# A change to a kernel

A Trainium2 kernel in Tile. Each change is traced through the code before it is run; then its result is given, and at the end why.

## The inputs

From the reference program:

~~~python
D_MODEL = 1024
BATCH = 1
SEQ = 256
DEPTH = 2
N_HEADS = 8
KV_HEADS = 2
GROUP = N_HEADS // KV_HEADS
HEAD_DIM = 64
Q_DIM = N_HEADS * HEAD_DIM
KV_DIM = KV_HEADS * HEAD_DIM
WINDOW = 128
BLOCK = 128
NUM_BUCKETS = 32
MAX_DISTANCE = 128
CONV_DIM = 512
CONV_WIDTH = 31
N_BRANCHES = 2
GATE_DIM = N_BRANCHES * D_MODEL
IN_DIM = Q_DIM + 2 * KV_DIM + 2 * CONV_DIM + GATE_DIM
D_FF = 2816
PLE_DIM = 256
NEG_INF = -1e9
kernel_name = "hybrid_gated_swa_conformer_encoder"
_drawn_inputs = setup_inputs
def setup_inputs(seed: int = 0) -> dict:
    key = jax.random.key(seed)
    ks = jax.random.split(key, 26)
    f32 = jnp.float32
    def w(k, shape, fan_in):
        return jax.random.normal(k, shape, f32) * (fan_in ** -0.5)
    def gain(k, shape):
        return 1.0 + 0.02 * jax.random.normal(k, shape, f32)
    L, D = DEPTH, D_MODEL
    return {
        "x": jax.random.normal(ks[0], (BATCH, SEQ, D), f32),
        "p": jax.random.normal(ks[1], (DEPTH, BATCH, SEQ, PLE_DIM), f32),
        "rel_bias": 0.1 * jax.random.normal(ks[2], (NUM_BUCKETS, N_HEADS), f32),
        "norm_ffn1": gain(ks[3], (L, D)),
        "w_ffn1_in": w(ks[4], (L, D, 2 * D_FF), D),
        "w_ffn1_out": w(ks[5], (L, D_FF, D), D_FF),
        "norm_mix": gain(ks[6], (L, D)),
        "w_in": w(ks[7], (L, D, IN_DIM), D),
        "q_norm": gain(ks[8], (L, HEAD_DIM)),
        "k_norm": gain(ks[9], (L, HEAD_DIM)),
        "sink": 0.5 * jax.random.normal(ks[10], (L, N_HEADS), f32),
        "conv_w": w(ks[11], (L, CONV_WIDTH, CONV_DIM), CONV_WIDTH),
        "conv_b": 0.02 * jax.random.normal(ks[12], (L, CONV_DIM), f32),
        "conv_ln_g": gain(ks[13], (L, CONV_DIM)),
        "conv_ln_b": 0.02 * jax.random.normal(ks[14], (L, CONV_DIM), f32),
        "w_attn_out": w(ks[15], (L, Q_DIM, D), Q_DIM),
        "w_conv_out": w(ks[16], (L, CONV_DIM, D), CONV_DIM),
        "w_o": w(ks[17], (L, D, D), D),
        "norm_ffn2": gain(ks[18], (L, D)),
        "w_ffn2_in": w(ks[19], (L, D, 2 * D_FF), D),
        "w_ffn2_out": w(ks[20], (L, D_FF, D), D_FF),
        "norm_pe": gain(ks[21], (L, D)),
        "w_pe_gate": w(ks[22], (L, D, D), D),
        "w_pe_proj": w(ks[23], (L, PLE_DIM, D), PLE_DIM),
    }
def setup_inputs(seed=0):
    import zlib
    import numpy as np
    out = dict(_drawn_inputs(seed))
    spreads = {}
    factors = {'rel_bias': 8.0,
     'norm_ffn1': 5.686,
     'norm_mix': 6.101,
     'q_norm': 8.0,
     'k_norm': 8.0,
     'sink': 8.0,
     'conv_b': 14.215,
     'conv_ln_g': 18.909,
     'conv_ln_b': 24.563,
     'norm_ffn2': 6.232,
     'norm_pe': 64.0}
    for name, (base, spread) in spreads.items():
        noise = np.random.default_rng([zlib.crc32(name.encode()), seed]).standard_normal(out[name].shape)
        drawn = base * np.exp(spread * noise) if base else spread * noise
        out[name] = __import__('jax').numpy.asarray(drawn.astype(out[name].dtype))
    for name, factor in factors.items():
        out[name] = (out[name] * factor).astype(out[name].dtype)
    return out
~~~

## The kernel

This version passes the check below. Parts that the changes do not touch are left out, as marked.

~~~python
import math
from contextlib import ExitStack
import concourse.bass as bass
import concourse.tile as tile
from concourse import mybir
from concourse.masks import make_identity
from concourse._compat import with_exitstack
F32 = mybir.dt.float32
F32R = mybir.dt.float32r
AF = mybir.ActivationFunctionType
ALU = mybir.AluOpType
AX = mybir.AxisListType
P = 128
T = 256
D = 1024
KD = D // P
L = 2
FF = 2816
KF = FF // P
HD = 64
QD = 512
CD = 512
KC = CD // P
TAPS = 31
PAD = TAPS // 2
GROUP = 4
NH = 8
PLE = 256
NREL = 512
# ... lines 30 to 35 stand in the diff
        self.nc, self.raw_pool, self.w_pool = nc, raw_pool, w_pool
        self.units, self.specs = [], []
        self.raw, self.ready, self.held, self.hooks = {}, {}, {}, []
        self.next_load = self.next_prep = self.next_get = 0
    def unit(self, k, n, sources):
        self.units.append((k, n, sources))
        return len(self.units) - 1
    def spec(self, k, n, pieces):
        self.specs.append((k, n, pieces, False))
    def raw_spec(self, unit, k, c0, n):
        self.specs.append((k, n, [(unit, 0, c0, 0, n)], True))
# ... lines 47 to 49 left out
    def load_upto(self, u):
        while self.next_load <= min(u, self.limit(), len(self.units) - 1):
# ... lines 52 to 54 left out
            for place, src in sources:
                self.nc.sync.dma_start(place(v), src)
            self.raw[self.next_load] = v
            self.next_load += 1
    def prep_upto(self, i):
        nc = self.nc
        while self.next_prep <= min(i, len(self.specs) - 1):
            k, n, pieces, as_is = self.specs[self.next_prep]
            for u, *_ in pieces:
                self.load_upto(u + RAW_BUFS - 2)
                if u >= self.next_load:
                    return
            if as_is:
                ((u, k0, s0, _, w),) = pieces
                self.ready[self.next_prep] = self.raw[u][:, k0 : k0 + k, s0 : s0 + w]
                self.next_prep += 1
                continue
            hi = self.w_pool.tile([P, KD * P], F32R, name="w_hi")
            lo = self.w_pool.tile([P, KD * P], F32R, name="w_lo")
            hv = hi[:, : k * n].rearrange("p (k n) -> p k n", n=n)
            lv = lo[:, : k * n].rearrange("p (k n) -> p k n", n=n)
            for u, k0, s0, d0, w in pieces:
                src = self.raw[u][:, k0 : k0 + k, s0 : s0 + w]
                nc.scalar.copy(out=hv[:, :, d0 : d0 + w], in_=src)
                nc.vector.tensor_tensor(
                    out=lv[:, :, d0 : d0 + w],
                    in0=src,
                    in1=hv[:, :, d0 : d0 + w].bitcast(F32),
                    op=ALU.subtract,
                )
            self.ready[self.next_prep] = (hv, lv)
            self.next_prep += 1
    def later(self, n, fn):
        self.hooks.append((self.next_get + n - 1, fn))
    def finish(self):
        for _, fn in self.hooks:
            fn()
        self.hooks = []
    def get(self):
        i = self.next_get
        due = [fn for at, fn in self.hooks if at <= i]
        self.hooks = [h for h in self.hooks if h[0] > i]
        for fn in due:
            fn()
        self.prep_upto(i + LOOK)
        self.next_get += 1
        return self.ready.pop(i)
@with_exitstack
def encoder_kernel(ctx: ExitStack, tc: tile.TileContext, a: dict, out: bass.AP):
    nc = tc.nc
    PS = bass.MemoryType.PSUM
    const = ctx.enter_context(tc.tile_pool(name="const", bufs=1))
    raw_pool = ctx.enter_context(tc.tile_pool(name="raw_pool", bufs=RAW_BUFS))
    w_pool = ctx.enter_context(tc.tile_pool(name="w_pool", bufs=W_BUFS))
    xp = ctx.enter_context(tc.tile_pool(name="xp", bufs=1))
    tmp = ctx.enter_context(tc.tile_pool(name="tmp", bufs=2))
    dram = ctx.enter_context(tc.tile_pool(name="dram", bufs=1, space=bass.MemoryType.DRAM))
    mmp = ctx.enter_context(tc.tile_pool(name="mmp", bufs=4, space=PS))
    atp = ctx.enter_context(tc.tile_pool(name="atp", bufs=2, space=PS))
    def mm_tile(name):
        return mmp.tile([P, 512], F32, name=name, tag="mm")
    def at_tile(name):
        return atp.tile([P, 1024], F32, name=name, tag="at")
    ident = const.tile([P, P], F32, name="ident")
    make_identity(nc, ident)
    x_ld = raw_pool.tile([P, 2, D], F32, name="x_ld", tag="raw")
    xv = a["x"][0].rearrange("(t p) d -> p t d", p=P)
    for i in range(4):
        s = slice(i * 256, (i + 1) * 256)
# ... lines 124 to 139 stand in the diff
        for name in rows:
            n = 1 if name in ("q_norm", "k_norm") else a[name].shape[1] // P
            col[name] = (c0 + r0, n)
            r0 += L * n
        ps = mm_tile("ps_par")
        nc.tensor.transpose(ps[:, :r0], tile_[:r0, :], ident[:r0, :r0])
# ... lines 146 to 152 stand in the diff
    def cols_unit(w, k, c0, n):
        return ws.unit(k, n, [(whole, w[: k * P, c0 : c0 + n].rearrange("(k p) n -> p k n", p=P))])
    def ffn_specs(w_in, w_out, quick=False):
        for j in range(KF // 2):
            if quick and j == 0:
                for c in range(2):
                    for c0 in (0, FF):
                        u = cols_unit(w_in, KD, c0 + c * P, P)
                        ws.spec(KD, P, [(u, 0, 0, 0, P)])
# ... lines 162 to 164 left out
            for c in range(2):
                ws.spec(KD, P, [(ug, 0, c * P, 0, P)])
                ws.spec(KD, P, [(uu, 0, c * P, 0, P)])
        for f in range(KD // 2):
            us = [
                ws.unit(n, 256, [(whole, w_out[k0 * P : (k0 + n) * P, f * 256 : (f + 1) * 256].rearrange("(k p) n -> p k n", p=P))])
                for k0, n in KGROUPS
            ]
            for c in range(2):
                for u, (_, n) in zip(us, KGROUPS):
                    ws.spec(n, P, [(u, 0, c * P, 0, P)])
    KGROUPS = [(0, 8), (8, 7), (15, 7)]
# ... lines 177 to 188 stand in the diff
        uq0 = cols_unit(w, KD, 0, 256)
# ... lines 190 to 195 stand in the diff
            for c in range(2):
                ws.spec(KD, P, [(u, 0, c * P, 0, P)])
        w = a["w_attn_out"][l]
        for j in range(2):
            src = w[:, j * 512 : (j + 1) * 512].rearrange("(v c p) n -> v p c n", v=2, p=HD)
            u = ws.unit(KC, 512, [
                (lambda v: v[0:HD], src[0]),
                (lambda v: v[HD : 2 * HD], src[1]),
            ])
            for c in range(2):
                ws.raw_spec(u, KC, c * 256, 256)
        w = a["w_conv_out"][l]
        for j in range(2):
            u = cols_unit(w, KC, j * 512, 512)
            for c in range(2):
                ws.raw_spec(u, KC, c * 256, 256)
        w = a["w_o"][l]
        for j in range(4):
            u = cols_unit(w, KD, j * 256, 256)
            for c in range(2):
                ws.spec(KD, P, [(u, 0, c * P, 0, P)])
# ... lines 217 to 235 left out
    for h in range(2):
        nc.gpsimd.memset(head_sel[h * HD : (h + 1) * HD, h : h + 1], 1.0 / HD)
# ... lines 238 to 241 left out
    def pcol(name, l, k):
        c0, n = col[name]
        return par[:, c0 + l * n + k : c0 + l * n + k + 1]
    def mm3(ps, w, x, first=True, last=True, k0=0, x_k0=0, n_k=None, cols=slice(0, P)):
        (wh, wl), (xh, xl) = w, x
        n_k = wh.shape[1] if n_k is None else n_k
        for k in range(n_k):
            kx = x_k0 + k
            f, e = first and k == 0, last and k == n_k - 1
# ... lines 251 to 256 stand in the diff
            xp.tile([P, KD, T], F32R, name=name + "h", tag=tag + "h"),
            xp.tile([P, KD, T], F32R, name=name + "l", tag=tag + "l"),
# ... lines 259 to 265 stand in the diff
            fn()
            if i == 0:
                flush()
        pending.append(evac)
    def rsqrt_of(ps, eps, name, **kw):
        sd = tmp.tile([P, T], F32, name="sd", bufs=1)
        nc.scalar.activation(out=sd, in_=ps, func=AF.Sqrt, bias=eps)
        r = tmp.tile([P, T], F32, name=name, **kw)
        nc.vector.reciprocal(out=r, in_=sd)
        return r
    def newton(r, v, n):
        t = tmp.tile([P, n], F32, name="nwt", tag=f"nwt{n}")
        nc.vector.tensor_tensor(out=t, in0=r, in1=r, op=ALU.mult)
# ... lines 279 to 284 stand in the diff
        def add(self, src):
            if self.acc is None:
                self.acc = tmp.tile([P, T], F32, name="sq_acc")
                nc.scalar.activation(out=self.acc, in_=src, func=AF.Square)
                return
            sq = tmp.tile([P, T], F32, name="sq")
# ... lines 291 to 296 stand in the diff
            ps = mm_tile("ps_stat")
            nc.tensor.matmul(ps[:, :T], ones_d, self.acc, start=True, stop=True)
            if tokens:
                for t in range(2):
                    nc.tensor.matmul(
# ... lines 302 to 307 stand in the diff
                sd = tmp.tile([P, 4], F32, name="sd_tok")
                nc.scalar.activation(out=sd, in_=m, func=AF.Sqrt, bias=eps6)
                self.r_tok = tmp.tile([P, 4], F32, name="r_tok")
                nc.vector.reciprocal(out=self.r_tok, in_=sd)
                self.eps_tok = tmp.tile([P, 4], F32, name="eps_tok")
                nc.vector.tensor_scalar(
                    out=self.eps_tok, in0=m, scalar1=1e-6, scalar2=1e-6, op0=ALU.add, op1=ALU.mult
                )
    def emit_x(k, gain, xn, stat):
        src = x32[:, k, :]
        nc.scalar.activation(out=xn[0][:, k, :], in_=src, func=AF.Copy, scale=gain)
        nc.vector.scalar_tensor_tensor(
            out=xn[1][:, k, :], in0=src, scalar=gain, in1=xn[0][:, k, :].bitcast(F32),
            op0=ALU.mult, op1=ALU.subtract,
        )
        stat.add(src)
    def bcast(r, n):
        return r.unsqueeze(1).broadcast_to([P, n, T])
    def split(dst, src, c=None):
# ... lines 327 to 367 stand in the diff
        rows, cw_ld, onehot, rb = late.pop("ld")
        place_params(rows, rows_late, n_par)
        cw = const.tile([P, L, TAPS, KC], F32, name="cw")
        for l in range(L):
            ps = mm_tile("ps_cw")
            nc.tensor.transpose(ps[:, : TAPS * KC], cw_ld[:, l, :], ident[: TAPS * KC, : TAPS * KC])
            nc.scalar.copy(out=cw[:, l].rearrange("p t c -> p (t c)"), in_=ps[:, : TAPS * KC])
        late["cw"] = cw
        kg = const.tile([P, L], F32, name="kg")
        cq, ck = col["q_norm"][0], col["k_norm"][0]
        nc.vector.scalar_tensor_tensor(
            out=kg, in0=par[:, cq : cq + L], scalar=HD ** -0.5, in1=par[:, ck : ck + L], op0=ALU.mult, op1=ALU.mult
        )
        late["kg"] = kg
        ps = mm_tile("ps_rb")
        nc.tensor.matmul(ps[:NH, :], rb, onehot, start=True, stop=True)
# ... lines 384 to 390 left out
        nc.scalar.dma_start(bias, skew)
        late["bias"] = bias
    def ffn(hp, l, x_in, stat_in, gain_name, xn, stat, hooks):
        h = (
            hp.tile([P, KF, T], F32R, name="h_hi"),
# ... lines 396 to 413 stand in the diff
                nc.vector.scalar_tensor_tensor(
                    out=x32[:, f, :], in0=ps[:, :T], scalar=0.5, in1=x32[:, f, :], op0=ALU.mult, op1=ALU.add
                )
                emit_x(f, pcol(gain_name, l, f), xn, stat)
            group(
                [
                    lambda i=i, k0=k0: mm3(ps[:, :T], ws.get(), h, first=i == 0, last=i == 2, x_k0=k0)
                    for i, (k0, n) in enumerate(KGROUPS)
                ],
                evac,
# ... lines 424 to 430 left out
        flush()
    def mix(l, u, st, xn, stat):
        cw, kg, bias, sink = (late[n] for n in ("cw", "kg", "bias", "sink"))
        with tc.tile_pool(name="mix_pool", bufs=1) as mp:
            cpad = mp.tile([P, KC, T + 2 * PAD], F32, name="cpad")
# ... lines 436 to 445 stand in the diff
                if t == 0:
                    nc.vector.tensor_scalar(
                        out=y[:, i, :], in0=src, scalar1=w, scalar2=pcol("conv_b", l, i), op0=ALU.mult, op1=ALU.add
                    )
                else:
                    nc.vector.scalar_tensor_tensor(
# ... lines 452 to 471 stand in the diff
            def keys_values():
                ps = at_tile("ps_kv").rearrange("p (t n) -> p t n", t=2)
                def half(i):
                    wh, wl = ws.get()
                    for t in range(2):
                        ts = slice(t * P, (t + 1) * P)
                        for k in range(KC):
                            kx = i * KC + k
# ... lines 480 to 483 left out
                def evac():
                    ms = tmp.tile([P, 4], F32, name="ms_k")
                    for t in range(2):
                        for h in range(2):
                            junk = tmp.tile([P, HD], F32, name="junk")
                            nc.scalar.activation(
                                out=junk, in_=ps[:, t, h * HD : (h + 1) * HD], func=AF.Square, scale=HD ** -0.5,
                                accum_out=ms[:, 2 * t + h : 2 * t + h + 1],
                            )
                        nc.scalar.activation(
                            out=vt[:, t, :], in_=ps[:, t, P : 2 * P], func=AF.Copy,
                            scale=st.r_tok[:, 2 * t : 2 * t + 1],
                        )
                    rk = tmp.tile([P, 4], F32, name="rk")
                    for t in range(2):
                        nc.scalar.activation(
                            out=rk[:, 2 * t : 2 * t + 2], in_=ms[:, 2 * t : 2 * t + 2], func=AF.Sqrt,
                            bias=st.eps_tok[:, 2 * t : 2 * t + 1],
                        )
                    nc.vector.reciprocal(out=rk, in_=rk)
                    vk = tmp.tile([P, 4], F32, name="vk")
                    for t in range(2):
                        nc.vector.tensor_scalar(out=vk[:, 2*t:2*t+2], in0=ms[:, 2*t:2*t+2], scalar1=st.eps_tok[:, 2 * t : 2 * t + 1], scalar2=None, op0=ALU.add)
                    newton(rk, vk, 4)
                    for t in range(2):
                        for h in range(2):
                            s = slice(h * HD, (h + 1) * HD)
                            nc.scalar.activation(
# ... lines 512 to 518 stand in the diff
                        nc.tensor.transpose(pt[:, t * P : (t + 1) * P], kn[:, t, :], ident)
# ... lines 520 to 526 stand in the diff
                ps = mm_tile("ps_q")
                def evac():
                    nc.scalar.copy(out=qT[:, c, :], in_=ps[:, :T])
                    nc.scalar.activation(out=sqq[:, c, :], in_=ps[:, :T], func=AF.Square)
# ... lines 531 to 537 stand in the diff
                for t in range(2):
                    for c in range(GROUP):
                        i = (t * GROUP + c) * 2
                        nc.tensor.matmul(
                            ps[:, i : i + 2], sqq[:, c, t * P : (t + 1) * P], head_sel, start=True, stop=True
                        )
                for t in range(2):
                    s = slice(8 * t, 8 * t + 8)
                    nc.scalar.activation(
                        out=rq[:, s], in_=ps[:, s], func=AF.Sqrt, bias=st.eps_tok[:, 2 * t : 2 * t + 1]
                    )
                nc.vector.reciprocal(out=rq, in_=rq)
                vq = tmp.tile([P, 16], F32, name="vq")
                for t in range(2):
                    s = slice(8 * t, 8 * t + 8)
                    nc.vector.tensor_scalar(out=vq[:, s], in0=ps[:, s], scalar1=st.eps_tok[:, 2 * t : 2 * t + 1], scalar2=None, op0=ALU.add)
# ... lines 554 to 557 left out
            def scores(qb, v):
                ps = at_tile("ps_s").rearrange("p (c k) -> p c k", c=GROUP)
                s = mp.tile([P, GROUP, T], F32, name="s", tag="s", bufs=2)
                for c in range(GROUP):
                    nc.tensor.matmul(
                        ps[:, c, :],
                        qT[v * HD : (v + 1) * HD, c, qb * P : (qb + 1) * P],
                        kT[v * HD : (v + 1) * HD, :],
                        start=True, stop=True,
                    )
                off = P - qb * P
                nm = tmp.tile([P, GROUP], F32, name="nm")
                for c in range(GROUP):
                    i = (qb * GROUP + c) * 2 + v
                    hd = l * NH + v * GROUP + c
                    nc.scalar.activation(out=s[:, c, :], in_=ps[:, c, :], func=AF.Copy, scale=rq[:, i : i + 1])
                    nc.vector.tensor_tensor_reduce(
                        out=s[:, c, :], in0=s[:, c, :], in1=bias[:, v * GROUP + c, off : off + T],
                        scale=1.0, scalar=sink[:, hd : hd + 1], op0=ALU.add, op1=ALU.max,
                        accum_out=nm[:, c : c + 1],
                    )
                nc.vector.tensor_scalar(out=nm, in0=nm, scalar1=-1.0, scalar2=None, op0=ALU.mult)
                den = tmp.tile([P, GROUP], F32, name="den")
                for c in range(GROUP):
                    nc.scalar.activation(
                        out=s[:, c, :], in_=s[:, c, :], func=AF.Exp, bias=nm[:, c : c + 1],
                        accum_out=den[:, c : c + 1],
                    )
                hs = slice(l * NH + v * GROUP, l * NH + (v + 1) * GROUP)
                es = tmp.tile([P, GROUP], F32, name="es")
                nc.vector.tensor_tensor(out=es, in0=nm, in1=sink[:, hs], op=ALU.add)
                nc.scalar.activation(out=es, in_=es, func=AF.Exp)
# ... lines 590 to 596 stand in the diff
                ps = at_tile("ps_pt").rearrange("p (b c q) -> p b c q", b=2, c=GROUP)
                for b in range(2):
                    for c in range(GROUP):
                        nc.tensor.transpose(ps[:, b, c, :], s[:, c, b * P : (b + 1) * P], ident)
                pT = mp.tile([P, 2, GROUP * P], F32, name="pTs", tag="pTs", bufs=2)
                nc.scalar.copy(out=pT, in_=ps.rearrange("p b c q -> p b (c q)"))
                sc[qb, v] = pT
            def gather(qb, v):
                pT = sc.pop((qb, v))
                if v == 0:
                    o_ps[qb] = mm_tile("ps_o")
                for b in range(2):
                    nc.tensor.matmul(
                        o_ps[qb][v * HD : (v + 1) * HD, :],
                        vt[:, b, v * HD : (v + 1) * HD], pT[:, b, :],
                        start=b == 0, stop=b == 1,
                    )
# ... lines 614 to 627 stand in the diff
                def evac():
                    nc.vector.tensor_tensor(out=g[:, i, :], in0=ps[:, :T], in1=st.r, op=ALU.mult)
# ... lines 630 to 641 stand in the diff
            def products(ps, x):
                w = ws.get()
                for c in range(2):
                    for k in range(KC):
                        nc.tensor.matmul(
                            ps[:, c * T : (c + 1) * T], w[:, k, c * P : (c + 1) * P], x[:, k, :],
                            start=k == 0, stop=k == KC - 1,
                        )
            def attn_out(f):
                ps = mm_tile("ps_ao")
                def evac():
                    gs = g[:, f : f + 2, :]
                    nc.vector.tensor_tensor(out=gs, in0=ps.rearrange("p (c t) -> p c t", c=2), in1=gs, op=ALU.mult)
                group([lambda: products(ps, o)], evac)
            def ln_mean():
                ps = mm_tile("ps_mu")
                for i in range(KC):
                    nc.tensor.matmul(ps[:, :T], ones_c, y[:, i, :], start=i == 0, stop=i == KC - 1)
                for i in range(0, KC, 2):
                    nc.vector.tensor_tensor(
                        out=y[:, i : i + 2, :], in0=y[:, i : i + 2, :], in1=bcast(ps[:, :T], 2), op=ALU.subtract
                    )
                    nc.scalar.activation(out=sqq[:, i : i + 2, :], in_=y[:, i : i + 2, :], func=AF.Square)
            def ln_scale():
                ps = mm_tile("ps_var")
                for i in range(KC):
                    nc.tensor.matmul(ps[:, :T], ones_c, sqq[:, i, :], start=i == 0, stop=i == KC - 1)
                rs = rsqrt_of(ps[:, :T], eps5, "rs", bufs=1)
                for i in range(KC):
                    nc.vector.tensor_tensor(out=y[:, i, :], in0=y[:, i, :], in1=rs, op=ALU.mult)
                    nc.scalar.activation(
# ... lines 673 to 685 stand in the diff
                    mp.tile([P, KC, T], F32R, name=f"ym_h{i}", tag="s", bufs=2),
                    mp.tile([P, KC, T], F32R, name=f"ym_l{i}", tag="pTs", bufs=2),
                )
                for i in range(2)
            ]
            def conv_out(f):
                ps = mm_tile("ps_co")
                def evac():
                    gs = g[:, KD + f : KD + f + 2, :]
                    nc.vector.tensor_tensor(out=gs, in0=ps.rearrange("p (c t) -> p c t", c=2), in1=gs, op=ALU.mult)
                    nc.vector.tensor_tensor(out=gs, in0=gs, in1=g[:, f : f + 2, :], op=ALU.add)
                    yh, yl = ym[f // KC]
                    split((yh[:, f % KC : f % KC + 2, :], yl[:, f % KC : f % KC + 2, :]), gs)
                group([lambda: products(ps, y)], evac)
# ... lines 700 to 702 left out
            def mix_out(f):
                ps = mm_tile("ps_wo")
                def evac():
                    nc.vector.tensor_tensor(out=x32[:, f, :], in0=ps[:, :T], in1=x32[:, f, :], op=ALU.add)
                    emit_x(f, pcol("norm_ffn2", l, f), xn, stat)
                def both():
                    w = ws.get()
                    for i in range(2):
                        mm3(ps[:, :T], w, ym[i], first=i == 0, last=i == 1, k0=i * KC, n_k=KC)
                group([both], evac)
            for f in range(KD):
                mix_out(f)
            flush()
# ... lines 716 to 721 stand in the diff
                sg = tmp.tile([P, T], F32, name="sg")
# ... lines 723 to 749 stand in the diff
            ws.finish()
# ... lines 751 to 757 stand in the diff
        pT = (hp.tile([P, 2, T], F32R, name="pT_h"), hp.tile([P, 2, T], F32R, name="pT_l"))
        ps = mm_tile("ps_pt")
        for e in range(2):
            for t in range(2):
                nc.tensor.transpose(
                    ps[:, e * T + t * P : e * T + (t + 1) * P], p_ld[:, t, e * P : (e + 1) * P], ident
# ... lines 764 to 766 left out
    st = r_cur
    for l in range(L):
        with tc.tile_pool(name="ffn1_pool", bufs=1) as hp:
            hooks = {1: lambda: late_loads(hp), 5: lambda: late_tables(hp)} if l == 0 else {}
            xn, stat = new_x("xa", f"xm{l}"), Stat()
            ffn(hp, l, x_cur, st, "norm_mix", xn, stat, hooks)
        x_cur, st = xn, stat.finish(2, tokens=True)
        xn, stat = new_x("xa", f"xf{l}"), Stat()
        mix(l, x_cur, st, xn, stat)
        x_cur, st = xn, stat.finish(2)
        with tc.tile_pool(name="ffn2_pool", bufs=1) as hp:
            xe = (hp.tile([P, KD, T], F32R, name="xe_h"), hp.tile([P, KD, T], F32R, name="xe_l"))
            stat = Stat()
            ffn(hp, l, x_cur, st, "norm_pe", xe, stat, {0: lambda: embed_load(l, hp), 4: lambda: embed_input(hp)})
            x_cur, st = xe, stat.finish(4)
            xn, stat = (new_x("xa", f"xn{l}") if l + 1 < L else None), Stat()
            embed(l, x_cur, st, xn, stat)
            x_cur, st = xn, stat.finish(2)
# ... lines 785 to 794 left out
_INS = [
    "x", "p", "rel_bias", "norm_ffn1", "w_ffn1_in", "w_ffn1_out", "norm_mix", "w_in", "q_norm", "k_norm",
    "sink", "conv_w", "conv_b", "conv_ln_g", "conv_ln_b", "w_attn_out", "w_conv_out", "w_o",
    "norm_ffn2", "w_ffn2_in", "w_ffn2_out", "norm_pe", "w_pe_gate", "w_pe_proj",
]
def kernel(**inputs):
# ... lines 801 to 803 left out
    nc = bacc.Bacc("TRN2", target_bir_lowering=False, num_devices=1)
    arrays, args = {}, {}
    for name in _INS + ["onehot"]:
        v = rel_onehot() if name == "onehot" else np.ascontiguousarray(inputs[name])
# ... lines 808 to 814 stand in the diff
~~~

## The check

Each version is built for the chip and then run in the instruction-level simulator with its race detector on. The run must end, and the outputs must be finite and agree with the reference within bounds. A version can fail by a data race, a semaphore race, a deadlock, NaN or inf, wrong values, a read of memory that it has not written, or a refusal by the build. The simulator fills memory that was never written with NaN and refuses most reads of bytes that still belong to an earlier tile. Tile gives a tile its slot at its first write; tiles of one tag take their slots in the order in which the code first writes them, while other ready work may be reordered; a deadlock over slots is found when the kernel is built.

## Change 1, to the kernel above

~~~diff
--- before.py
+++ after.py
@@ -30,6 +30,7 @@
 NEG = -1e9
 LOOK = 5
 RAW_BUFS = 4
+BACKGROUND = 1000
 W_BUFS = 6
 class Weights:
     def __init__(self, nc, raw_pool, w_pool):
@@ -124,16 +125,16 @@
         nc.sync.dma_start(x_ld[:, :, s], xv[:, :, s])
     col = {}
     par = const.tile([P, 96], F32, name="par")
-    def load_params(tile_, rows):
+    def load_params(tile_, rows, load):
         r0 = 0
         for name in rows:
             if name in ("q_norm", "k_norm"):
                 for hf in range(2):
-                    nc.scalar.dma_start(tile_[r0 : r0 + L, hf * HD : (hf + 1) * HD], a[name])
+                    load(tile_[r0 : r0 + L, hf * HD : (hf + 1) * HD], a[name])
                 r0 += L
                 continue
             n = a[name].shape[1] // P
-            nc.scalar.dma_start(tile_[r0 : r0 + L * n, :], a[name].rearrange("l (k p) -> (l k) p", p=P))
+            load(tile_[r0 : r0 + L * n, :], a[name].rearrange("l (k p) -> (l k) p", p=P))
             r0 += L * n
     def place_params(tile_, rows, c0):
         r0 = 0
@@ -146,7 +147,7 @@
         nc.scalar.copy(out=par[:, c0 : c0 + r0], in_=ps[:, :r0])
         return c0 + r0
     rows_first = const.tile([L * KD, P], F32, name="rows_first")
-    load_params(rows_first, ("norm_ffn1",))
+    load_params(rows_first, ("norm_ffn1",), nc.scalar.dma_start)
     ws = Weights(nc, raw_pool, w_pool)
     def whole(v):
         return v
@@ -177,12 +178,13 @@
     def mix_specs(l):
         w = a["w_in"][l]
         c0 = QD + 2 * P
-        for j in range(2):
+        def conv_specs(j):
             uv = cols_unit(w, KD, c0 + j * 256, 256)
             ug = cols_unit(w, KD, c0 + CD + j * 256, 256)
             for c in range(2):
                 ws.spec(KD, P, [(uv, 0, c * P, 0, P)])
                 ws.spec(KD, P, [(ug, 0, c * P, 0, P)])
+        conv_specs(0)
         ukv = cols_unit(w, KD, QD, 256)
         for i in range(2):
             ws.spec(KC, 256, [(ukv, i * KC, 0, 0, 256)])
@@ -190,6 +192,7 @@
         uq1 = cols_unit(w, KD, 256, 256)
         for c in range(GROUP):
             ws.spec(KD, P, [(uq0, 0, c * HD, 0, HD), (uq1, 0, c * HD, HD, HD)])
+        conv_specs(1)
         g0 = QD + 2 * P + 2 * CD
         for j in range(8):
             u = cols_unit(w, KD, g0 + j * 256, 256)
@@ -251,6 +254,20 @@
             nc.tensor.matmul(ps, wh[:, k0 + k, cols], xh[:, kx, :], start=f, stop=False)
             nc.tensor.matmul(ps, wh[:, k0 + k, cols], xl[:, kx, :], start=False, stop=False)
             nc.tensor.matmul(ps, wl[:, k0 + k, cols], xh[:, kx, :], start=False, stop=e)
+    def pair(name, x, fresh):
+        if not fresh:
+            ps = mm_tile(name).rearrange("p (c t) -> p c t", c=2)
+            return ps, [lambda c=c: mm3(ps[:, c, :], ws.get(), x) for c in range(2)]
+        ps = at_tile(name).rearrange("p (c t) -> p c t", c=2)[:, :, :T]
+        w = []
+        def start(c):
+            w.append(ws.get())
+            mm3(ps[:, c, :], w[c], x, last=False, n_k=KD - 1)
+        def end():
+            start(1)
+            for c in range(2):
+                mm3(ps[:, c, :], w[c], x, first=False, k0=KD - 1, x_k0=KD - 1, n_k=1)
+        return ps, [lambda: start(0), end]
     x32 = xp.tile([P, KD, T], F32, name="x32", tag="x32")
     def new_x(tag, name):
         return (
@@ -259,7 +276,7 @@
         )
     pending = []
     def flush():
-        while pending:
+        while pending and gate.ready:
             pending.pop(0)()
     def group(products, evac):
         for i, fn in enumerate(products):
@@ -279,6 +296,8 @@
         nc.vector.tensor_tensor(out=t, in0=t, in1=v, op=ALU.mult)
         nc.vector.tensor_scalar(out=t, in0=t, scalar1=-0.5, scalar2=1.5, op0=ALU.mult, op1=ALU.add)
         nc.vector.tensor_tensor(out=r, in0=r, in1=t, op=ALU.mult)
+    class gate:
+        ready = True
     class Stat:
         def __init__(self):
             self.acc = None
@@ -291,6 +310,7 @@
             nc.scalar.activation(out=sq, in_=src, func=AF.Square)
             nc.gpsimd.tensor_tensor(out=self.acc, in0=self.acc, in1=sq, op=ALU.add)
         def finish(self, after, tokens=False):
+            gate.ready = False
             ws.later(after, lambda: self.done(tokens))
             return self
         def done(self, tokens):
@@ -302,6 +322,7 @@
                         ps[:, T + 2 * t : T + 2 * t + 2], self.acc[:, t * P : (t + 1) * P], ones_d[:, 0:2],
                         start=True, stop=True,
                     )
+            gate.ready = True
             self.r = rsqrt_of(ps[:, :T], eps6, "r_x")
             if tokens:
                 m = ps[:, T : T + 4]
@@ -327,41 +348,44 @@
         hi, lo = dst
         nc.scalar.copy(out=hi, in_=src)
         nc.vector.tensor_tensor(out=lo, in0=src, in1=hi.bitcast(F32), op=ALU.subtract)
-    n_par = place_params(rows_first, ("norm_ffn1",), 0)
     x_cur = new_x("xa", "x0")
     stat = Stat()
     halves = [at_tile(f"ps_xt{i}").rearrange("p (k t) -> p k t", t=T) for i in range(2)]
-    for k in range(KD):
-        ps = halves[k // 4][:, k % 4, :]
-        for t in range(2):
-            nc.tensor.transpose(ps[:, t * P : (t + 1) * P], x_ld[:, t, k * P : (k + 1) * P], ident)
-        gain = pcol("norm_ffn1", 0, k)
-        nc.scalar.activation(out=x_cur[0][:, k, :], in_=ps, func=AF.Copy, scale=gain)
-        nc.vector.scalar_tensor_tensor(
-            out=x_cur[1][:, k, :], in0=ps, scalar=gain, in1=x_cur[0][:, k, :].bitcast(F32),
-            op0=ALU.mult, op1=ALU.subtract,
-        )
-    ws.prep_upto(1)
-    for i in range(2):
-        nc.vector.tensor_copy(x32[:, 4 * i : 4 * i + 4, :], halves[i])
-        for k in range(4 * i, 4 * i + 4):
-            stat.add(x32[:, k, :])
-    r_cur = stat.finish(3)
+    with tc.manual_schedule():
+        n_par = place_params(rows_first, ("norm_ffn1",), 0)
+        for k in range(KD):
+            ps = halves[k // 4][:, k % 4, :]
+            for t in range(2):
+                nc.tensor.transpose(ps[:, t * P : (t + 1) * P], x_ld[:, t, k * P : (k + 1) * P], ident)
+            gain = pcol("norm_ffn1", 0, k)
+            nc.scalar.activation(out=x_cur[0][:, k, :], in_=ps, func=AF.Copy, scale=gain)
+            nc.vector.scalar_tensor_tensor(
+                out=x_cur[1][:, k, :], in0=ps, scalar=gain, in1=x_cur[0][:, k, :].bitcast(F32),
+                op0=ALU.mult, op1=ALU.subtract,
+            )
+        ws.prep_upto(1)
+        for k in range(KD):
+            stat.add(halves[k // 4][:, k % 4, :])
+        for i in range(2):
+            nc.vector.tensor_copy(x32[:, 4 * i : 4 * i + 4, :], halves[i])
+    r_cur = stat.finish(5)
     late = {}
     rows_late = ("norm_mix", "norm_ffn2", "norm_pe", "conv_b", "conv_ln_g", "conv_ln_b", "q_norm", "k_norm")
     def late_loads(hp):
+        def load(dst, src):
+            tc.keep_in_program_order(nc.sync.dma_start(dst, src))
         rows = hp.tile([80, P], F32, name="rows_late")
-        load_params(rows, rows_late)
+        load_params(rows, rows_late, load)
         cw_ld = hp.tile([TAPS * KC, L, P], F32, name="cw_ld")
         for l in range(L):
-            nc.scalar.dma_start(cw_ld[:, l, :], a["conv_w"][l].rearrange("t (c p) -> (t c) p", p=P))
+            load(cw_ld[:, l, :], a["conv_w"][l].rearrange("t (c p) -> (t c) p", p=P))
         onehot = hp.tile([33, NREL], F32, name="onehot")
-        nc.scalar.dma_start(onehot, a["onehot"])
+        load(onehot, a["onehot"])
         rb = const.tile([33, NH], F32, name="rb")
         nc.gpsimd.memset(rb[32:33, :], NEG)
-        nc.scalar.dma_start(rb[0:32, :], a["rel_bias"])
+        load(rb[0:32, :], a["rel_bias"])
         sink = const.tile([P, L * NH], F32, name="sink")
-        nc.scalar.dma_start(sink, a["sink"].rearrange("l h -> (l h)").partition_broadcast(P))
+        load(sink, a["sink"].rearrange("l h -> (l h)").partition_broadcast(P))
         late["sink"] = sink
         late["ld"] = rows, cw_ld, onehot, rb
     def late_tables(hp):
@@ -396,18 +420,18 @@
             hp.tile([P, KF, T], F32R, name="h_lo"),
         )
         def gate_up(j):
-            ps = mm_tile("ps_gu")
+            ps, products = pair("ps_gu", x_in, j == 0)
             def evac():
                 gu = tmp.tile([P, 2, T], F32, name="gu")
                 nc.vector.tensor_tensor(
-                    out=gu, in0=ps.rearrange("p (c t) -> p c t", c=2), in1=bcast(stat_in.r, 2), op=ALU.mult
+                    out=gu, in0=ps, in1=bcast(stat_in.r, 2), op=ALU.mult
                 )
                 sg = tmp.tile([P, T], F32, name="sg")
                 nc.scalar.activation(out=sg, in_=gu[:, 0, :], func=AF.Silu)
                 hh = tmp.tile([P, T], F32, name="hh")
                 nc.vector.tensor_tensor(out=hh, in0=sg, in1=gu[:, 1, :], op=ALU.mult)
                 split((h[0][:, j, :], h[1][:, j, :]), hh)
-            group([lambda c=c: mm3(ps[:, c * T : (c + 1) * T], ws.get(), x_in) for c in range(2)], evac)
+            group(products, evac)
         def down(f):
             ps = mm_tile("ps_fo")
             def evac():
@@ -436,10 +460,6 @@
             nc.gpsimd.memset(cpad[:, :, 0:PAD], 0.0)
             nc.gpsimd.memset(cpad[:, :, PAD + T :], 0.0)
             y = mp.tile([P, KC, T], F32, name="y")
-            bg = []
-            def run_bg(n):
-                for _ in range(min(n, len(bg))):
-                    bg.pop(0)()
             def tap(i, t):
                 src = cpad[:, i, t : t + T]
                 w = cw[:, l, t, i : i + 1]
@@ -452,20 +472,23 @@
                         out=y[:, i, :], in0=src, scalar=w, in1=y[:, i, :], op0=ALU.mult, op1=ALU.add
                     )
             def conv_in(i):
-                ps = mm_tile("ps_c")
+                ps, products = pair("ps_c", u, i == 0)
                 def evac():
                     cc = tmp.tile([P, 2, T], F32, name="gu")
                     nc.vector.tensor_tensor(
-                        out=cc, in0=ps.rearrange("p (c t) -> p c t", c=2), in1=bcast(st.r, 2), op=ALU.mult
+                        out=cc, in0=ps, in1=bcast(st.r, 2), op=ALU.mult
                     )
                     sg = tmp.tile([P, T], F32, name="sg")
                     nc.scalar.activation(out=sg, in_=cc[:, 1, :], func=AF.Sigmoid)
                     nc.vector.tensor_tensor(out=cpad[:, i, PAD : PAD + T], in0=sg, in1=cc[:, 0, :], op=ALU.mult)
-                    bg.extend([(lambda i=i, t=t: tap(i, t)) for t in range(TAPS)])
-                group([lambda c=c: mm3(ps[:, c * T : (c + 1) * T], ws.get(), u) for c in range(2)], evac)
-            for i in range(KC):
-                conv_in(i)
-                run_bg(5)
+                    p0 = tc.cur_priority
+                    tc.cur_priority = p0 + BACKGROUND
+                    for t in range(TAPS):
+                        tap(i, t)
+                    tc.cur_priority = p0
+                group(products, evac)
+            conv_in(0)
+            conv_in(1)
             vt = mp.tile([P, 2, P], F32, name="vt")
             kn = mp.tile([P, 2, P], F32, name="kn")
             kT = mp.tile([P, T], F32, name="kT")
@@ -512,7 +535,7 @@
                                 out=kn[:, t, s], in_=ps[:, t, s], func=AF.Copy,
                                 scale=rk[:, 2 * t + h : 2 * t + h + 1],
                             )
-                    ws.later(3, turn)
+                    ws.later(5, turn)
                 def turn():
                     pt = mm_tile("ps_kt")
                     for t in range(2):
@@ -520,7 +543,6 @@
                     nc.scalar.activation(out=kT, in_=pt[:, :T], func=AF.Copy, scale=kg[:, l : l + 1])
                 group([lambda i=i: half(i) for i in range(2)], evac)
             keys_values()
-            run_bg(8)
             qT = mp.tile([P, GROUP, T], F32, name="qT")
             sqq = mp.tile([P, GROUP, T], F32, name="sqq", tag="sqq")
             def queries(c):
@@ -531,7 +553,6 @@
                 group([lambda: mm3(ps[:, :T], ws.get(), u)], evac)
             for c in range(GROUP):
                 queries(c)
-                run_bg(5)
             rq = mp.tile([P, 16], F32, name="rq")
             def query_norms():
                 ps = mm_tile("ps_rq")
@@ -590,7 +611,9 @@
                 nc.vector.tensor_tensor(out=den, in0=den, in1=es, op=ALU.add)
                 nc.vector.reciprocal(out=den, in_=den)
                 for c in range(GROUP):
-                    nc.scalar.activation(out=s[:, c, :], in_=s[:, c, :], func=AF.Copy, scale=den[:, c : c + 1])
+                    nc.vector.tensor_scalar(
+                        out=s[:, c, :], in0=s[:, c, :], scalar1=den[:, c : c + 1], scalar2=None, op0=ALU.mult
+                    )
                 sc[qb, v] = s
             def attend(qb, v):
                 s = sc.pop((qb, v))
@@ -614,14 +637,16 @@
                 if v == 1:
                     ov = o_ps.pop(qb).rearrange("p (c q) -> p c q", c=GROUP)
                     nc.scalar.copy(out=o[:, :, qb * P : (qb + 1) * P], in_=ov)
-            sched = {
-                1: [query_norms],
-                2: [lambda: scores(0, 0)], 4: [lambda: scores(0, 1)],
-                5: [lambda: attend(0, 0)], 6: [lambda: gather(0, 0), lambda: scores(1, 0)],
-                7: [lambda: attend(0, 1)], 8: [lambda: gather(0, 1), lambda: scores(1, 1)],
-                9: [lambda: attend(1, 0)], 10: [lambda: gather(1, 0)],
-                11: [lambda: attend(1, 1)], 12: [lambda: gather(1, 1)],
-            }
+            for at, fn in (
+                (2, query_norms), (4, lambda: scores(0, 0)), (7, lambda: scores(0, 1)),
+                (8, lambda: attend(0, 0)), (9, lambda: gather(0, 0)), (10, lambda: scores(1, 0)),
+                (11, lambda: attend(0, 1)), (12, lambda: gather(0, 1)), (13, lambda: scores(1, 1)),
+                (14, lambda: attend(1, 0)), (15, lambda: gather(1, 0)),
+                (17, lambda: attend(1, 1)), (18, lambda: gather(1, 1)),
+            ):
+                ws.later(at, fn)
+            conv_in(2)
+            conv_in(3)
             g = mp.tile([P, 2 * KD, T], F32, name="g")
             def gates(i):
                 ps = mm_tile("ps_g")
@@ -630,12 +655,9 @@
                 group([lambda: mm3(ps[:, :T], ws.get(), u)], evac)
             def squash(i):
                 gs = g[:, i : i + 4, :]
-                nc.scalar.activation(out=gs, in_=gs, func=AF.Sigmoid)
+                tc.keep_in_program_order(nc.scalar.activation(out=gs, in_=gs, func=AF.Sigmoid))
             for i in range(2 * KD):
-                for fn in sched.get(i, []):
-                    fn()
                 gates(i)
-                run_bg(4)
                 if i == 13:
                     for k in (0, 4, 8):
                         squash(k)
@@ -673,13 +695,12 @@
                         out=y[:, i, :], in_=y[:, i, :], func=AF.Silu,
                         scale=pcol("conv_ln_g", l, i), bias=pcol("conv_ln_b", l, i),
                     )
-            run_bg(1000)
+            ln_mean()
             attn_out(0)
             squash(12)
-            ln_mean()
             attn_out(2)
+            ln_scale()
             attn_out(4)
-            ln_scale()
             attn_out(6)
             ym = [
                 (
@@ -716,6 +737,11 @@
     def embed(l, x_in, st, xn, stat):
         pw = [ws.get(), ws.get()]
         pl = late["pT"]
+        pe = [None, None]
+        def project(i):
+            pe[i] = at_tile("ps_pp").rearrange("p (f t) -> p f t", t=T)
+            for f in range(4):
+                mm3(pe[i][:, f, :], pw[i], pl, cols=slice(f * P, (f + 1) * P))
         def one(f):
             ps = mm_tile("ps_pe")
             def evac():
@@ -723,27 +749,24 @@
                 nc.vector.tensor_tensor(out=sg, in0=ps[:, :T], in1=st.r, op=ALU.mult)
                 nc.scalar.activation(out=sg, in_=sg, func=AF.Sigmoid)
                 hh = tmp.tile([P, T], F32, name="hh")
-                nc.vector.tensor_tensor(out=hh, in0=ps[:, T:], in1=sg, op=ALU.mult)
+                nc.vector.tensor_tensor(out=hh, in0=pe[f // 4][:, f % 4, :], in1=sg, op=ALU.mult)
                 nc.vector.tensor_tensor(out=x32[:, f, :], in0=hh, in1=x32[:, f, :], op=ALU.add)
                 if xn is not None:
                     emit_x(f, pcol("norm_ffn1", l + 1, f), xn, stat)
                 elif f < KD - 1:
                     ws.later(2, lambda: put(f))
-            group(
-                [
-                    lambda: mm3(ps[:, :T], ws.get(), x_in),
-                    lambda: mm3(ps[:, T:], pw[f // 4], pl, cols=slice((f % 4) * P, (f % 4 + 1) * P)),
-                ],
-                evac,
-            )
+            group([lambda: mm3(ps[:, :T], ws.get(), x_in)], evac)
         def put(f):
-            po = at_tile("ps_out")
+            po = mm_tile("ps_out")
             for t in range(2):
                 nc.tensor.transpose(po[:, t * P : (t + 1) * P], x32[:, f, t * P : (t + 1) * P], ident)
-            ot = tmp.tile([P, 2, P], F32, name="ot", tag="hh")
+            ot = tmp.tile([P, 2, P], F32, name="ot", bufs=3)
             nc.scalar.copy(out=ot, in_=po[:, :T].rearrange("p (t q) -> p t q", t=2))
             nc.sync.dma_start(out[0].rearrange("(t p) d -> p t d", p=P)[:, :, f * P : (f + 1) * P], ot)
+        project(0)
         for f in range(KD):
+            if f == 3:
+                project(1)
             one(f)
         flush()
         if xn is None:
@@ -751,7 +774,7 @@
             put(KD - 1)
     def embed_load(l, hp):
         p_ld = hp.tile([P, 2, PLE], F32, name="p_ld")
-        nc.scalar.dma_start(p_ld, a["p"][l, 0].rearrange("(t p) e -> p t e", p=P))
+        tc.keep_in_program_order(nc.sync.dma_start(p_ld, a["p"][l, 0].rearrange("(t p) e -> p t e", p=P)))
         late["p_ld"] = p_ld
     def embed_input(hp):
         p_ld = late.pop("p_ld")
@@ -808,7 +831,7 @@
         arrays[f"in_{name}_dram"] = v
         args[name] = nc.dram_tensor(f"in_{name}_dram", v.shape, mybir.dt.from_np(v.dtype), kind="ExternalInput").ap()
     out = nc.dram_tensor("out_0_dram", (1, T, D), F32, kind="ExternalOutput").ap()
-    with tile.TileContext(nc, schedule_with_timeline_sim=True) as tc:
+    with tile.TileContext(nc) as tc:
         encoder_kernel(tc, args, out)
     r = run(nc, [arrays], core_ids=[0])
     return r.results[0]["out_0_dram"]
~~~

### Trace

1. Hunks in order.
- `BACKGROUND = 1000`: a priority offset only.
- `load_params`: takes the issuing call as `load`.
- `mix_specs`: second conv pair moves behind the queries.
- `pair`: new; `fresh` uses tag "at" and delays the k=7 products.
- `flush`, `gate`, `finish`, `done`: evacuations are held until the statistic exists.
- Prologue: `manual_schedule`, `stat.add` from PSUM, `finish(5)`.
- `late_loads`, `embed_load`: DMAs move to sync.
- `gate_up`, `conv_in`: use `pair`; taps are emitted inside the evacuation.
- Attention: hooks replace `sched`; den scaling goes to VectorE; `turn` moves to 5; `ln_mean`/`ln_scale` move.
- `embed`: `project` on tag "at"; `put` on "mm"; `ot` gets 3 buffers.
- Context loses the timeline option.

2. Does the consumer order match the spec order? Number the mix gets from 0. Specs: conv i=0,1 take 0..3, kv 4..5, queries 6..9, conv i=2,3 take 10..13, gates 14..29. Calls: `conv_in(0)`, `conv_in(1)`, `keys_values()`, four `queries`, `conv_in(2)`, `conv_in(3)`, sixteen `gates`. The counts and order agree, and `conv_specs(1)` starts at column 256, which is i=2.

3. Does `pair` sum every k once? `start(c)` runs k=0..6 with `last=False`, so its last matmul has stop False and k=0 has start True. `end` gets the second weight, runs its k=0..6, then k0=7, x_k0=7, n_k=1, `first=False` for both. That is eight k per half, one start and one stop. Two groups are open together. A tile of 1024 fp32 viewed as c=2 puts the halves 512 words, 2 KiB, apart: two banks. The PSUM page of the Trainium skill says `first_mm` clears one 2 KiB bank's bits on the written quadrants, so the second start leaves the first half alone. In the non-fresh form both halves share a bank, but half 0 is complete before half 1 starts.

4. Is w[0] overwritten before its k=7 products? Get i prepares to i+5, filling all six slots; get i+1 prepares i+6, which needs a slot while w[0] has reads still to come. Tile i is released after all its accessors, the k=7 matmuls included, so the copy into i+6 waits. Can that cycle? Those matmuls need w[0], w[1] and x[7], and x[7] was emitted before the get. Nothing they need comes from tile i+6. The wait is one-way.

5. Is `st.r` ever read before `done`? First FFN: `finish(5)` sets the hook at get 4. `gate_up(0)` uses gets 0,1 and `gate_up(1)` gets 2,3; both flushes see ready False. In `gate_up(2)`, get 4 runs `done`, then `flush` emits both evacuations. "mm" tiles then: ps_gu(1), ps_stat, ps_gu(2), within four. `finish(2)` fires at get 1, inside `end`, before the evacuation is appended. `finish(4)` in `embed`: gets 0,1 are pw, get 2 is f=0, get 3 is f=1 and runs `done` before its flush. Each phase's closing `flush()` comes before the next `finish`, with ready True. Nothing is stranded.

6. Do the hooks keep attention's order? The `later` loop runs at next_get=10, so each fires at 9+n: query_norms 11, scores(0,0) 13, scores(0,1) 16, attend 17, gather 18, scores(1,0) 19, attend 20, gather 21, scores(1,1) 22, attend 23, gather 24, attend 26, gather 27. The key evacuation runs after get 6, so `turn` fires at 7+4=11, before 13. The queries(3) evacuation is flushed after get 10, before query_norms. Tag "s" has two buffers: s(1,0) at 19 follows attend(0,0) at 17; s(1,1) at 22 follows attend(0,1) at 20. ps_o lives from 18 to 21 while gates use the remaining "mm" slots, and of the PSUM tags its completion needs only "at" tiles. `attn_out` begins at get 30, after 27.

7. Do the taps finish before `ln_mean`? The evacuation of i=3 is flushed in `gates(0)`. All 31 taps on y[:, i] are traced before `ln_mean` reads y, and priority does not remove tracked dependencies. `ln_mean` writes sqq long after query_norms read it. gates(15) is evacuated in the flush of `attn_out(0)`, and `squash(12)` follows. `ln_scale` is traced before `products(ps, y)`.

8. Prologue: raw slots hold x_ld plus units. With program order pinned, could unit 3 want x_ld's slot too early? `prep_upto(1)` comes after the transposes that read x_ld. The third "at" tile needs halves[0], whose last readers are the adds and copies, already traced. `stat.add` gives ScalarE a PSUM input; GpSimd touches only acc and sq in SBUF. ScalarE and VectorE read the same banks, which tracked same-bank serialisation covers. `limit()` is left out; nothing is inferred from it.

9. Sync DMAs kept in program order: p_ld may wait for mix memory, whose readers need weights loaded earlier in that queue; later loads are not needed for its release. rows and cw_ld are read by `late_tables` at j=5, after the loads at j=1. The dependency points backward. DMA completion is covered by semaphores, which Tile emits.

10. `embed`: `project(0)` fills pe[0] and `project(1)` at f=3 fills pe[1], two "at" slots. The f=3 evacuation reads pe[0][:, 3], f=4 reads pe[1][:, 0]. Each mm3 group completes before the next start in its bank. The product takes one PSUM input and one SBUF input, legal on VectorE. `put` takes "mm"; the last one from the evacuation of f=6 is emitted by `ws.finish()`.

11. Space, in bytes: raw 32768; weights 49152; xp 24576; ffn2 pool 45056+16384+4096+2048=67584; tmp with the 3072 of `ot` about 20900; const about 16000 with an inferred 12288 bias. Sum about 210980 against about 208 KiB. It fits by about 2 KiB, although some const allocations are on left-out lines, so this margin is not proven.

12. No fault has been followed to a failure. The riskiest access is the delayed k=7 read of w[0] after a get that wants its slot; closed by release after all accessors, with the wait one-way. Remaining risk is the tight SBUF sum and the new scheduling calls. The forecast is a pass.

Verdict before the run: it passes the check (chance of passing: 82 in 100).

### Result

The version passed the check.

## Why change 1 passed

A near version read memory that it had not written, or went out of bounds:

~~~text
RuntimeError: Attempt to read data for sbuf tensor g_3087 (id: 373) accessed memory that's potentially conflicting with
  - onehot_285 (line 382, id: 54)
  - tb_580 (line 408, id: 93)
~~~

From that version to this one:

~~~diff
--- before.py
+++ after.py
@@ -696,7 +696,7 @@
                         scale=pcol("conv_ln_g", l, i), bias=pcol("conv_ln_b", l, i),
                     )
-            squash(12)
             ln_mean()
             attn_out(0)
+            squash(12)
             attn_out(2)
             ln_scale()
~~~

The easiest place to break was the last gate slice. `gates(15)` passes its `evac` to `group`, which only appends it to `pending`. `g[:, 15, :]` is written when the next group's first product is followed by `flush()`, and that group is `attn_out(0)`. `squash(12)` reads `g[:, i : i + 4, :]`, slices 12 to 15, so it must be traced after `attn_out(0)`. The passing version does that: `ln_mean()`, `attn_out(0)`, `squash(12)`.

The near version calls `squash(12)` before both. Nothing between the `group` call of `gates(15)` and that call runs `flush()`, so slice 15 still has no writer at the read. Tile builds dependencies from traced accesses and cannot order a read behind a write traced later. The message fits: the read of `g_3087` meets bytes of `onehot_285`, a tile of `ffn1_pool` that held that space before `mix_pool`, and of `tb_580`, whose line is left out. It does not name the slice; by the code only slice 15 has no writer at that read, since 12 to 14 were flushed by the following gate groups. The deciding rule, that evacuation is one group late, comes from the code; the refusal of the stale read comes from the message. Chip behaviour: not run.

The trace in hindsight. Step 7 decided it: "gates(15) is evacuated in the flush of `attn_out(0)`, and `squash(12)` follows". That is the order the near version breaks, though step 12 named the delayed k=7 read as the riskiest access instead. Recounted: hooks fire at 9+n, `turn` at 11, `attn_out` starts at get 30, and the ffn2 pool is 67584 bytes. Step 9 takes the hook numbers as j, and those lines in `ffn` are left out. Step 11 inferred the 12288-byte bias and the const total; the pass settles that the build finds space. It also settles the open doubt about the new scheduling calls for this check.

To carry over. Where evacuations are queued and run one group late, check for every moved reader which later group flushes the last write it needs, and that this group is traced before the reader.
